# A change to a kernel

A Trainium2 kernel in raw Bass. Each change is traced through the code before it is run; then its result is given, and at the end why.

## The inputs

From the reference program:

~~~python
D_MODEL = 1024
BATCH = 1
SEQ = 512
DEPTH = 2
N_MIXERS = 2
N_CONV_LAYERS = (DEPTH + 1) // 2
N_SGU_LAYERS = DEPTH // 2
CONV_WIDTH = 3
SGU_WIDTH = 2 * D_MODEL
SGU_HEADS = 8
SGU_HEAD_DIM = SGU_WIDTH // SGU_HEADS
CHUNK = 128
N_EXPERTS = 16
N_GROUPS = 4
EXPERTS_PER_GROUP = N_EXPERTS // N_GROUPS
TOP_K = 2
EXPERT_FF = D_MODEL // 2
DEEPNORM_ALPHA = (2 * DEPTH) ** 0.25
DEEPNORM_BETA = (8 * DEPTH) ** -0.25
LN_EPS = 1e-5
kernel_name = 'hybrid_conv_sgu_grouped_moe_deepnorm'
_drawn_inputs = setup_inputs
def setup_inputs(seed: int = 0) -> dict:
    key = jax.random.key(seed)
    ks = jax.random.split(key, 20)
    f32 = jnp.float32
    D, E, F = D_MODEL, N_EXPERTS, EXPERT_FF
    nrm = lambda k, shape, scale: jax.random.normal(k, shape, f32) * scale
    return {
        'x': nrm(ks[0], (BATCH, SEQ, D), 1.0),
        'a_w_in': nrm(ks[1], (N_CONV_LAYERS, D, 3 * D), D ** -0.5),
        'a_conv_w': nrm(ks[2], (N_CONV_LAYERS, CONV_WIDTH, D), CONV_WIDTH ** -0.5),
        'a_w_out': nrm(ks[3], (N_CONV_LAYERS, D, D), D ** -0.5 * DEEPNORM_BETA),
        'b_w_in': nrm(ks[4], (N_SGU_LAYERS, D, 2 * SGU_WIDTH), D ** -0.5),
        'b_ln_g': 1.0 + nrm(ks[5], (N_SGU_LAYERS, SGU_WIDTH), 0.02),
        'b_ln_b': nrm(ks[6], (N_SGU_LAYERS, SGU_WIDTH), 0.02),
        'b_ws': nrm(ks[7], (N_SGU_LAYERS, SGU_HEADS, CHUNK, CHUNK), CHUNK ** -0.5),
        'b_bs': 1.0 + nrm(ks[8], (N_SGU_LAYERS, SGU_HEADS, CHUNK), 0.1),
        'b_w_out': nrm(ks[9], (N_SGU_LAYERS, SGU_WIDTH, D), SGU_WIDTH ** -0.5 * DEEPNORM_BETA),
        'router_w': nrm(ks[10], (D, E), D ** -0.5),
        'router_bias': nrm(ks[11], (E,), 0.01),
        'moe_w_gate': nrm(ks[12], (DEPTH, E, D, F), D ** -0.5),
        'moe_w_up': nrm(ks[13], (DEPTH, E, D, F), D ** -0.5),
        'moe_w_down': nrm(ks[14], (DEPTH, E, F, D), F ** -0.5 * DEEPNORM_BETA),
        'ln_mix_g': 1.0 + nrm(ks[15], (DEPTH, D), 0.02),
        'ln_mix_b': nrm(ks[16], (DEPTH, D), 0.02),
        'ln_ffn_g': 1.0 + nrm(ks[17], (DEPTH, D), 0.02),
        'ln_ffn_b': nrm(ks[18], (DEPTH, D), 0.02),
    }
def setup_inputs(seed=0):
    import zlib
    import numpy as np
    out = dict(_drawn_inputs(seed))
    spreads = {}
    factors = {'b_ln_g': 3.956, 'b_ln_b': 5.588}
    for name, (base, spread) in spreads.items():
        noise = np.random.default_rng([zlib.crc32(name.encode()), seed]).standard_normal(out[name].shape)
        drawn = base * np.exp(spread * noise) if base else spread * noise
        out[name] = __import__('jax').numpy.asarray(drawn.astype(out[name].dtype))
    for name, factor in factors.items():
        out[name] = (out[name] * factor).astype(out[name].dtype)
    return out
~~~

## The kernel

This version passes the check below. Parts that the changes do not touch are left out, as marked.

~~~python
import concourse.bass as bass
from concourse import mybir
from contextlib import ExitStack
F32 = mybir.dt.float32
F32R = mybir.dt.float32r
BF16 = mybir.dt.bfloat16
I32 = mybir.dt.int32
ALU = mybir.AluOpType
ACT = mybir.ActivationFunctionType
AX = mybir.AxisListType
P = 128
D = 1024
S = 512
NT = S // P
KD = D // P
BANK = 512
E = 16
T = 112
TILES = -(-S // T)
G = 4
F = 512
KF = F // P
SGU = 2048
NC = SGU // P
# ... lines 25 to 27 left out
KB = 1024
UN = 1024
RING = 8
# ... lines 31 to 33 left out
GU, DN = KD, KF
EU = GU + DN
MOE = [OUT0 + KD, 0]
U0 = MOE[0] + E * EU
V0 = U0 + NC
SO0 = V0 + 16
MOE[1] = SO0 + 16
UNITS = MOE[1] + E * EU
def gu0(layer, e):
    return MOE[layer] + (0 if e == 0 else GU + EU * (e - 1))
def dn0(layer, e):
    return MOE[layer] + (GU + EU * e + GU if e < E - 1 else GU + EU * e)
# ... lines 46 to 48 left out
RAW_ORDER = [slot_of(MOE[0] + k) for k in range(RING)] + [RING + k for k in range(MORE)]
def layer_of(n):
    return next((l for l in (0, 1) if MOE[l] <= n < MOE[l] + E * EU), None)
def raw_slot(n):
    return slot_of(n) if layer_of(n) is None else RAW_ORDER[(n - MOE[layer_of(n)]) % len(RAW_ORDER)]
def last_users(slot):
    last, out = {}, []
    for n in range(UNITS):
        out.append(last.get(slot(n)))
# ... lines 58 to 76 stand in the diff
    for n in range(0, UNITS, 2):
        seen[raw_slot(n) // 2] += 1
        out += [seen[raw_slot(n) // 2]] * 2
    return out
PAIRS = pair_count()
def at(count, n, step, i):
    if isinstance(i, int):
        return count[n + step * i]
    return i * (count[n + step] - count[n]) + count[n]
class Chain:
    def __init__(self, eng, sem):
        self.eng, self.sem, self.n, self.i, self.per = eng, sem, 0, 0, 0
# ... lines 89 to 91 left out
    def sync(self):
        self.eng.wait_ge(self.sem, self.n if isinstance(self.i, int) else self.i * self.per + self.n)
# ... lines 94 to 96 left out
    def enter(self, i, per):
        self.i, self.per, self.start = i, per, self.n
    def leave(self, turns):
        assert self.n - self.start == self.per, (self.n - self.start, self.per)
        self.i, self.n = 0, self.start + self.per * turns
# ... lines 102 to 105 left out
def hybrid_decoder(nc, x, x_t, w_dense0, w_moe, w_dense1, conv_w, router_w, router_bias,
                   w_s, b_s, v_gain, v_bias, ln_par, out):
    ctx = ExitStack()
    with ctx:
        base = -(-nc.sbuf_base // 64) * 64
        top = [base]
        def place(name, shape, dt, offset=None):
            size = 2 if dt == BF16 else 4
            for d in shape[1:]:
                size *= d
            if offset is None:
                offset = top[0]
                top[0] += -(-size // 32) * 32
                assert top[0] <= nc.sbuf_usable_end, (name, top[0], nc.sbuf_usable_end)
            else:
                offset += zone
            return nc.alloc_sbuf_tensor_at(name, shape, dt, offset=offset)
        raw = place("raw", [P, RING, UN], F32)
        hi = place("hi", [P, RING, UN], F32R)
        lo = place("lo", [P, RING, UN], F32R)
# ... lines 126 to 129 left out
        xT_lo = place("xT_lo", [P, KD, S], F32R, 16 * KB)
        xT_raw = place("xT_raw", [P, KD, S], F32, 32 * KB)
        bz_hi = place("bz_hi", [P, KD, S], F32R, 32 * KB)
        bz_lo = place("bz_lo", [P, KD, S], F32R, 48 * KB)
        cgate = place("cgate", [P, S], F32, 64 * KB)
        ch = place("ch", [P, 2 + S], F32, 66 * KB)
        z = place("z", [P, S], F32, 69 * KB)
        U = place("U", [P, NC, S], F32, 32 * KB)
        V = place("V", [P, NC, NT, P], F32, 64 * KB)
        g2_hi = place("g2_hi", [P, NC // 2, S], F32R, 32 * KB)
        g2_lo = place("g2_lo", [P, NC // 2, S], F32R, 64 * KB)
        xTt = [place(f"xTt{l}", [P, KD, P], F32, o) for l, o in ((0, 8 * KB), (1, 56 * KB))]
        mix_par = [place(f"mix_par{l}", [P, 2, D], F32, o) for l, o in ((0, 72 * KB), (1, 48 * KB))]
        ffn_par = [place(f"ffn_par{l}", [P, 2, D], F32, o) for l, o in ((0, 72 * KB), (1, 40 * KB))]
        raw_more = [place(f"raw_more{l}", [P, MORE, UN], F32, o) for l, o in ((0, 40 * KB), (1, 64 * KB))]
        xg = place("xg", [P, 2, D], F32, 8 * KB)
        xgT_hi = place("xgT_hi", [P, KD, P], F32R, 16 * KB)
        xgT_lo = place("xgT_lo", [P, KD, P], F32R, 20 * KB)
        sgate = place("sgate", [P, F], F32, 24 * KB)
        hid = place("hid", [P, F], F32, 26 * KB)
        hT_hi = place("hT_hi", [P, KF, P], F32R, 28 * KB)
        hT_lo = place("hT_lo", [P, KF, P], F32R, 30 * KB)
        y = place("y", [P, 2, D], F32, 32 * KB)
        w_over = [place(f"w_over{l}", [P, 2, 2 * UN], F32, o) for l, o in ((0, 40 * KB), (1, 48 * KB))]
        y_over = place("y_over", [P, D], F32, 4 * KB)
        x_over = place("x_over", [P, KD, P], F32, 64 * KB)
        h_over = place("h_over", [P, KF, P], F32, 68 * KB)
        ident = place("ident", [P, P], F32)
        ones_f = place("ones_f", [P, P], F32, 68 * KB + 256)
# ... lines 159 to 202 left out
        def scratch(layer):
            at_ = 70 * KB if layer == 0 else wcT_at - zone
            out = {}
            for name, shape, dt in (
# ... lines 207 to 217 left out
                    ("gates", [P, NT, E], F32),
# ... lines 219 to 222 left out
                if name == "by_slot" and layer == 0:
                    at_ = 60 * KB
# ... lines 225 to 229 left out
        ps = ctx.enter_context(nc.psum_tensor("ps", [P, 8, BANK], F32))
        x_rows = nc.dram_tensor("x_rows", [S, D], F32)
        x_mid = nc.dram_tensor("x_mid", [S, D], F32)
        y_rows = [nc.dram_tensor(f"y_rows{l}", [2 * S, D], F32) for l in (0, 1)]
        def sem(name):
            return ctx.enter_context(nc.semaphore(name))
# ... lines 236 to 242 stand in the diff
        small_in = sem("small_in")
        ws_in = sem("ws_in")
        par_in = sem("par_in")
        consts = sem("consts")
# ... lines 247 to 281 left out
        xgT_lo_ready = sem("xgT_lo_ready")
        silu_ready = sem("silu_ready")
        hid_ready = sem("hid_ready")
        hT_ready = sem("hT_ready")
        hT_hi_ready = sem("hT_hi_ready")
        hT_lo_ready = sem("hT_lo_ready")
        y_copied = sem("y_copied")
# ... lines 289 to 309 left out
        sg_ready = sem("sg_ready")
        sg_taken = sem("sg_taken")
        g_hi_ready = sem("g_hi_ready")
        g_lo_ready = sem("g_lo_ready")
# ... lines 314 to 329 stand in the diff
                return raw[:, s:s + count, :]
            return raw_more[layer_of(n)][:, s - RING:s - RING + count, :]
        def flat(slots_):
            return slots_.rearrange("p u n -> p (u n)")
        def split_hi(act, n, step=0, i=0):
            s = slot_of(n)
            if n % 2 == 0:
                act.wait_ge(raw_in[raw_slot(n) // 2], at(PAIRS, n, step, i) * 16)
# ... lines 338 to 348 stand in the diff
            return nc.tensor.matmul(out_, a_lo, b_hi, start=False, stop=last)
        TRB = (2, 0)
        TRF = (2, 4, 2, 2)
        LGB = (4, 2)
# ... lines 353 to 356 left out
        def tile_of(t, j):
            return t[:, j, :] if isinstance(j, int) else t[:, bass.ds(j, 1), :].rearrange("p a s -> p (a s)")
# ... lines 359 to 362 left out
        def slots_hot(eng, out_, pos, t):
            return eng.tensor_tensor(out_[:, :, :], iota_s[:, None, :].to_broadcast([P, E, P]),
# ... lines 365 to 391 left out
        def wait_rows_out(eng, layer):
            for b in range(2):
                eng.wait_ge(y_out[b], 16 * (E // 2) * (layer + 1))
        def slots(banks):
            return banks.rearrange("p b (k s) -> p (b k) s", s=P)[:, :, 0:T]
# ... lines 397 to 408 left out
        def heavy(eng, layer):
            eng.wait_ge(most_ready, layer + 1)
            return eng.value_load(most[0:1, layer:layer + 1], min_val=0, max_val=S)
        def overflow_pool(pool, layer, spare):
            o, load = over[layer], heavy(pool, layer)
            chain = Chain(pool, o.pool)
            def expert(turn, e):
# ... lines 416 to 418 left out
                dst = odx[:, e:e + 1] if isinstance(e, int) else odx[:, bass.ds(e, 1)]
                chain.step(nc.gpsimd.tensor_copy(out_col[:, 0:1], dst))
                used = q * EP
                if not isinstance(e, int):
                    pool.reg_mov(spare, used)
                    used = spare
# ... lines 425 to 434 left out
                if not isinstance(e, int):
                    pool.reg_mov(spare, over_)
                    over_ = spare
                wait_rows_out(pool, layer)
                scatter(pool, layer, y_over[0:T, :], out_col[0:T, 0:1]).then_inc(o.out, 16)
                pool.wait_ge(o.out, over_)
            for turn in range(1, TILES):
# ... lines 442 to 448 stand in the diff
                        expert(turn, i + 1)
                    chain.leave(E - 1)
        def overflow_dve(dve, layer):
            o, load = over[layer], heavy(dve, layer)
            chain = Chain(dve, o.dve)
            for turn in range(1, TILES):
                q0 = E * (turn - 1)
                with dve.If(load > T * turn):
                    dve.wait_ge(hT_lo_ready, E * (layer + 1))
                    dve.wait_ge(gates_done, layer + 1)
                    chain.step(nc.vector.tensor_scalar(scr[layer]["place_"][:, :, :], posm[:, :, :], float(T * turn), None,
                                                       ALU.subtract))
# ... lines 461 to 468 left out
                    dve.wait_ge(y_copied, E * (layer + 1))
# ... lines 470 to 474 left out
                    with dve.Fori(0, E) as e:
                        dve.wait_ge(o.silu, e + (q0 + 1))
                        nc.vector.tensor_tensor(hid[0:T, :], sgate[0:T, :], ps[0:T, 1, :], ALU.mult).then_inc(o.hid, 1)
                    dve.wait_ge(o.out, 16 * (q0 + E))
        def overflow_act(act, layer):
            o, load = over[layer], heavy(act, layer)
            def expert(turn, e):
                q = e + E * (turn - 1)
                act.wait_ge(o.tr, q + 1)
                nc.scalar.activation(x_over[:, :, 0:T], slots(ps[:, 5:7, :]), ACT.Copy).then_inc(o.xo, 1)
                act.wait_ge(o.used, q * EP + GU // 2)
                nc.scalar.activation(sgate[0:T, :], ps[0:T, 0, :], ACT.Silu).then_inc(o.silu, 1)
                act.wait_ge(o.hT, q + 1)
                nc.scalar.activation(h_over[:, :, 0:T], slots(ps[:, 4:5, :]), ACT.Copy).then_inc(o.hTo, 1)
# ... lines 489 to 491 left out
                weight = slot_gate[0:T, e:e + 1] if isinstance(e, int) else slot_gate[0:T, bass.ds(e, 1)]
                nc.scalar.activation(y_over[0:T, :], ps[0:T, 2:4, :].rearrange("p b n -> p (b n)"), ACT.Copy,
                                     scale=weight).then_inc(o.yo, 1)
# ... lines 495 to 500 left out
        def overflow_pe(pe, layer, sum_by_slot):
            o, load = over[layer], heavy(pe, layer)
            def expert(turn, e):
# ... lines 504 to 510 left out
                for k in range(EP):
# ... lines 512 to 521 left out
                    for u in range(2):
                        r = 2 * k + u
                        for h in range(2):
                            cols = slice(u * UN + h * BANK, u * UN + (h + 1) * BANK)
                            if r < GU:
                                ins = nc.tensor.matmul(ps[0:T, h, :], x_over[:, r, 0:T], w_over[layer][:, k % 2, cols],
                                                       start=(r == 0), stop=(r == GU - 1))
                            else:
                                ins = nc.tensor.matmul(ps[0:T, 2 + h, :], h_over[:, r - GU, 0:T], w_over[layer][:, k % 2, cols],
                                                       start=(r == GU), stop=(r == EU - 1))
                    ins.then_inc(o.used, 1)
            for turn in range(1, TILES):
                with pe.If(load > T * turn):
# ... lines 535 to 537 left out
                    pe.wait_ge(y_copied, E * (layer + 1))
                    pe.wait_ge(hT_lo_ready, E * (layer + 1))
                    expert(turn, 0)
                    with pe.Fori(0, E - 1) as i:
# ... lines 542 to 548 stand in the diff
            def load_pair(n, src, step=0, i=0):
# ... lines 550 to 563 stand in the diff
                  .then_inc(xt_in[c], 16)
                if c == 0:
                    load_pair(0, w_dense0[0, :, :])
            for m in (1, 2):
                load_pair(2 * m, w_dense0[m, :, :])
            with sp.Fori(0, 3) as i:
                for m in range(3):
                    load_pair(CRING + 2 * m, pair_of(w_dense0, 3 + m, i, 3), CRING, i)
            sp.dma_start(X[:, :, :], x.rearrange("(t p) d -> p t d", p=P)).then_inc(x_in, 16)
            for m in range(12, 16):
                load_pair(2 * m, w_dense0[m, :, :])
            def experts(layer):
                def expert_pair(c, i, k):
                    e = plus(c, i)
                    return w_moe[layer, e if isinstance(e, int) else sp.snap(e), k, :, :]
                def turn(e, i=0):
                    step = 0 if isinstance(i, int) else 2 * EU
                    for k in range(GU // 2):
                        load_pair(gu0(layer, e + 1) + 2 * k, expert_pair(e + 1, i, k), step, i)
                    for k in range(DN // 2):
                        load_pair(dn0(layer, e) + 2 * k, expert_pair(e, i, GU // 2 + k), step, i)
                for k in range(GU // 2):
                    load_pair(gu0(layer, 0) + 2 * k, w_moe[layer, 0, k, :, :])
                turn(0)
                turn(1)
                with sp.Fori(0, 6) as i:
                    turn(2, i)
                    turn(3, i)
                turn(14)
                for k in range(DN // 2):
# ... lines 594 to 601 stand in the diff
                    sp.dma_start(Y[layer][0][:, t, :], y_rows[layer][t * P:(t + 1) * P, :]).then_inc(first_in[t], 16)
                sp.wait_ge(y_out[1], 16 * 8 * (layer + 1))
                for t in range(NT):
                    sp.dma_start(Y[layer][1][:, t, :], y_rows[layer][S + t * P:S + (t + 1) * P, :]) \
                      .then_inc(second_in[t], 16)
            experts(0)
            for k in range(4):
                load_pair(U0 + 2 * k, w_dense1[k, :, :])
            sums(0)
            with sp.Fori(0, 5) as i:
                for m in range(4):
                    load_pair(U0 + 8 + 2 * m, pair_of(w_dense1, 4 + m, i, 4), RING, i)
# ... lines 614 to 616 left out
        def _(pool):
            chain = Chain(pool, pool_step)
            spare = pool.alloc_register("spare")
# ... lines 620 to 640 left out
            chain.post(nc.gpsimd.tensor_copy(no_row[:, 0:1], iota_i[:, 0:1]))
            chain.step(nc.gpsimd.iota(iota_i[:, 1:2], pattern=[[0, 1]], base=-S, channel_multiplier=-1))
            nc.gpsimd.tensor_copy(no_row[:, 1:2], iota_i[:, 1:2]).then_inc(consts, 1)
# ... lines 644 to 703 stand in the diff
            overflow_pool(pool, 0, spare)
            for t in range(NT):
                pool.wait_ge(second_in[t], 16)
            pool.dma_start(bsb[:, :, :].rearrange("p h i -> p (h i)"), b_s.partition_broadcast(P)).then_inc(bs_in, 16)
            experts(1)
            overflow_pool(pool, 1, spare)
# ... lines 710 to 714 left out
        def _(act):
            preloads = Chain(act, act_step)
            def copy(o, i_):
                return nc.scalar.activation(o, i_, ACT.Copy)
# ... lines 719 to 723 left out
            for c in range(4):
                act.wait_ge(xt_in[c], 16)
                copy(xT_hi[:, 2 * c:2 * c + 2, :], xT_raw[:, 2 * c:2 * c + 2, :]).then_inc(xt_hi, 1)
# ... lines 727 to 734 left out
            def conv_tile(c, i, ahead):
# ... lines 736 to 741 left out
                copy(cgate[:, :], ps[:, 3 * (c % 2) + 1, :]).then_inc(c_ready, 1)
                split_hi(act, ahead[-1], CRING, i)
                act.wait_ge(bz_ready, j + 1)
                copy(tile_of(bz_hi, j), z[:, :]).then_inc(bz_hi_ready, 1)
# ... lines 746 to 756 left out
            def params(layer, which, dst):
                for k in range(2):
                    act.dma_start(dst[:, k, :], ln_par[layer, which, k, :].partition_broadcast(P)).then_inc(par_in, 16)
# ... lines 760 to 808 left out
            def experts(layer):
                m0 = E * layer
                def x_hi(c, i=0):
                    act.wait_ge(xgT_ready, plus(c + m0 + 1, i))
                    copy(xgT_hi[:, :, 0:T], slots(ps[:, 5:7, :])).then_inc(xgT_hi_ready, 1)
                def silu(c, step=0, i=0):
                    act.wait_ge(unit_used, at(INDEX, gu0(layer, c) + GU - 1, step, i) + 1)
                    if c + m0:
                        act.wait_ge(hid_ready, plus(c + m0, i))
                    nc.scalar.activation(sgate[0:T, :], ps[0:T, 0, :], ACT.Silu).then_inc(silu_ready, 1)
# ... lines 819 to 825 stand in the diff
                        act.wait_ge(y_out[c % 2], plus(16 * ((c + m0) // 2), i, 16))
# ... lines 827 to 848 stand in the diff
                params(layer, 1, ffn_par[layer])
                for k in range(GU - 1):
                    split_hi(act, gu0(layer, 1) + k)
                silu(0)
                x_hi(1)
                split_hi(act, gu0(layer, 1) + GU - 1)
                h_hi(0)
                turn(0)
                turn(1)
# ... lines 858 to 865 stand in the diff
            def finish(layer, t):
                if layer == 1 and t < NT - 1:
                    act.wait_ge(normed_p, t + 1)
# ... lines 869 to 874 left out
                for h in range(2):
                    act.wait_ge(tr_ready, TR_FFN + 2 * t + h + 1)
                    copy(xT_hi[:, 4 * h:4 * h + 4, t * P:(t + 1) * P],
                         ps[:, TRF[t] + h, :].rearrange("p (k s) -> p k s", k=4)).then_inc(xt_hi, 1)
            def combine(layer):
                preload(ACT.Sqrt)
                nc.scalar.activation(warm[:, :], eps[:, :], ACT.Copy).then_inc(over_done, 1)
                root(8 * layer + 4, 0)
                def scale(t):
                    act.wait_ge(rooted, t + 1)
                    nc.scalar.activation(X[:, t, :], X[:, t, :], ACT.Copy, scale=rstd[:, t:t + 1]).then_inc(scaled, 1)
# ... lines 886 to 905 left out
            with act.Fori(0, 2) as i:
                for a in range(8):
                    act.wait_ge(unit_used, plus(U0 + a + 1, i, 8))
# ... lines 909 to 927 left out
            for js in V_PARTS:
                for t in (2, 3):
                    nc.scalar.activation(V[:, js, t, :], V[:, js, t, :], ACT.Identity, scale=rstd[:, t:t + 1],
                                         bias=nmr[:, t:t + 1]).then_inc(v_normed_a, 1)
            for j in range(NC):
                act.wait_ge(g_ready, j + 1)
                copy(gated(j)[0], U[:, j, :]).then_inc(g_hi_ready, 1)
                if j % 2:
                    split_hi(act, SO0 + 4 + (j - 1) // 2)
# ... lines 937 to 939 left out
            for n in range(12, 16):
                split_hi(act, SO0 + n)
# ... lines 942 to 944 left out
            combine(1)
            act.wait_ge(out_done, 16 * NT)
        @block.vector
# ... lines 948 to 955 stand in the diff
                                        xT_hi[:, 2 * c:2 * c + 2, :], ALU.subtract).then_inc(xt_lo, 1)
                if c == 0:
                    own_lo(0)
            for n in range(1, CRING):
                own_lo(n)
# ... lines 961 to 963 left out
            def conv_tile(c, i, ahead):
                j = plus(c, i)
                for n in ahead[:-1]:
                    own_lo(n, CRING, i)
# ... lines 968 to 970 left out
                bank = 3 * (c % 2)
                chain.step(nc.vector.tensor_tensor(ch[:, 2:2 + S], cgate[:, :], ps[:, bank + 2, :], ALU.mult))
                tap = lambda k: cw[:, j:j + 1, k] if isinstance(j, int) else cw[:, bass.ds(j, 1), k]
# ... lines 974 to 977 left out
                nc.vector.tensor_tensor(z[:, :], z[:, :], ps[:, bank, :], ALU.mult).then_inc(bz_ready, 1)
# ... lines 979 to 1009 left out
            def mix_norm(layer, t):
                if t < NT - 1:
                    dve.wait_ge(mix_ready, (NT - 1) * layer + t + 1)
                else:
                    dve.wait_ge(unit_used, gu0(layer, 0))
                if layer == 0:
                    dve.wait_ge(x_in, 16)
                    b = (6, 0)[t % 2]
                    cols, src = slice(0, D), ps[:, b:b + 2, :].rearrange("p b n -> p (b n)")
                else:
                    cols, src = slice(BANK, D), ps[:, 4 + t, :]
# ... lines 1021 to 1063 left out
            def route_gates(layer):
# ... lines 1065 to 1067 left out
                gates, gsum = scr[layer]["gates"], scr[layer]["gsum"]
# ... lines 1069 to 1080 left out
                for part in (4, 5):
                    chain.step(nc.vector.tensor_copy(tok_par[:, :, :, part], gates[:, :, :]))
                    chain.step(nc.vector.tensor_tensor(gates[:, :, :], gates[:, :, :], tok_par[:, :, :, part], ALU.subtract))
                nc.vector.tensor_copy(tok_par[:, :, :, 6], gates[:, :, :]).then_inc(gates_done, 1)
# ... lines 1085 to 1090 left out
            def norm_and_route(layer):
                mix_norm(layer, 0)
                for t in range(1, NT):
                    mix_norm(layer, t)
# ... lines 1095 to 1103 stand in the diff
                    dve.wait_ge(xgT_hi_ready, plus(c + m0 + 1, i))
                    nc.vector.tensor_tensor(xgT_lo[:, :, 0:T], slots(ps[:, 5:7, :]), xgT_hi[:, :, 0:T], ALU.subtract) \
                             .then_inc(xgT_lo_ready, 1)
                def hidden(c, i=0):
                    dve.wait_ge(silu_ready, plus(c + m0 + 1, i))
                    if c + m0:
                        dve.wait_ge(hT_ready, plus(c + m0, i))
                    nc.vector.tensor_tensor(hid[0:T, :], sgate[0:T, :], ps[0:T, 1, :], ALU.mult).then_inc(hid_ready, 1)
                def h_lo(c, i=0):
# ... lines 1113 to 1133 stand in the diff
                    own_lo(gu0(layer, 1) + k)
                hidden(0)
                x_lo(1)
                own_lo(gu0(layer, 1) + GU - 1)
                h_lo(0)
                turn(0, gates=True)
                turn(1)
# ... lines 1141 to 1147 stand in the diff
            def combine(layer):
                def x_lo(t):
                    for h in range(2):
                        dve.wait_ge(xt_hi, 4 + 2 * t + h + 1)
                        dst = slice(4 * h, 4 * h + 4), slice(t * P, (t + 1) * P)
                        nc.vector.tensor_tensor(xT_lo[:, dst[0], dst[1]],
                                                ps[:, TRF[t] + h, :].rearrange("p (k s) -> p k s", k=4),
                                                xT_hi[:, dst[0], dst[1]], ALU.subtract).then_inc(xt_lo, 1)
# ... lines 1156 to 1158 left out
                def first(t):
# ... lines 1160 to 1163 left out
                def second(t):
                    norm(8 * layer + 4 + t, t, ffn_par[layer], 2 + 2 * layer, last_step=layer == 0 or t == NT - 1)
                first(0)
# ... lines 1167 to 1208 left out
            for js in V_PARTS:
                for t in (0, 1):
                    nc.vector.tensor_scalar(V[:, js, t, :], V[:, js, t, :], mv[:, t, 0:1], rstd[:, t:t + 1],
                                            ALU.subtract, ALU.mult).then_inc(v_normed, 1)
            dve.wait_ge(bs_in, 16)
            dve.wait_ge(ws_copied, 2)
            def g_lo(j):
                dve.wait_ge(g_hi_ready, j + 1)
                nc.vector.tensor_tensor(gated(j)[1], U[:, j, :], gated(j)[0], ALU.subtract).then_inc(g_lo_ready, 1)
# ... lines 1218 to 1247 left out
        def _(pe):
# ... lines 1249 to 1279 left out
            def mix(layer, t, between):
# ... lines 1281 to 1285 left out
                for m, (k, h, n) in enumerate(steps):
                    s = slot_of(n)
                    if layer == 0:
# ... lines 1289 to 1296 left out
                        cols, bank = slice(h * BANK, (h + 1) * BANK), (6, 0)[t % 2] + h
                        last_of_unit = h == 1
                        first, last = k == 0, k == KD - 1
                    else:
# ... lines 1301 to 1303 left out
                        cols, bank = slice((k % 2) * BANK, (k % 2 + 1) * BANK), 4 + t
                        last_of_unit = k % 2 == 1
                        first, last = k == 0, k == NC - 1
# ... lines 1307 to 1332 left out
            def positions(layer, t):
                pe.wait_ge(sel_ready, NT * layer + t + 1)
                dst = ps[:, LGB[layer], 160:160 + E]
                for u in range(t):
                    nc.tensor.matmul(dst, ones_b[:, :], sel[:, u, :], start=(u == 0), stop=False)
                nc.tensor.matmul(dst, tri[:, :], sel[:, t, :], start=(t == 0), stop=True).then_inc(pos_ready, 1)
# ... lines 1339 to 1352 left out
            def mix_and_route(layer):
                T = lambda t: lambda: turn_tile(8 * layer + t, t, TRB[layer])
# ... lines 1355 to 1368 left out
            def experts(layer):
                m0 = E * layer
                def turn_x(c, i=0):
                    pe.wait_ge(xg_in[c % 2], plus(16 * ((c + m0) // 2 + 1), i, 16))
                    if c + m0:
                        pe.wait_ge(xgT_lo_ready, plus(c + m0, i))
                    for k in range(KD):
                        ins = nc.tensor.transpose(ps[:, 5 + k // 4, (k % 4) * P:(k % 4) * P + T],
                                                  xg[0:T, c % 2, k * P:(k + 1) * P], ident[0:T, 0:T])
                    ins.then_inc(xgT_ready, 1)
                def gate_up(c, step=0, i=0):
                    pe.wait_ge(xgT_lo_ready, plus(c + m0 + 1, i))
                    if c + m0:
                        pe.wait_ge(hid_ready, plus(c + m0, i))
                    for k in range(GU):
                        n = gu0(layer, c) + k
                        s = slot_of(n)
                        wait_lo(pe, n, step, i)
                        for h in range(2):
                            cols = slice(h * F, (h + 1) * F)
                            ins = passes(ps[0:T, h, :], xgT_hi[:, k, 0:T], xgT_lo[:, k, 0:T], hi[:, s, cols], lo[:, s, cols],
                                         k == 0, k == GU - 1)
                        ins.then_inc(unit_used, 1)
                def turn_h(c, i=0):
                    pe.wait_ge(hid_ready, plus(c + m0 + 1, i))
                    if c + m0:
                        pe.wait_ge(hT_lo_ready, plus(c + m0, i))
                    for k in range(KF):
# ... lines 1397 to 1422 stand in the diff
                gate_up(0)
                turn_x(1)
                turn_h(0)
                turn(0, gates=True)
                turn(1)
# ... lines 1428 to 1435 stand in the diff
            def turned(t):
                if t > 1:
                    pe.wait_ge(xt_lo, 4 + 2 * t)
                turn_tile(4 + t, t, TRF[t])
            def u_tile(a, tok):
                n, s = U0 + a, slot_of(U0 + a)
                wait_lo(pe, n)
                for k in range(KD):
                    w = slice(k * P, (k + 1) * P)
                    ins = passes(ps[:, UB[a % 8], tok], hi[:, s, w], lo[:, s, w], xT_hi[:, k, tok], xT_lo[:, k, tok],
# ... lines 1446 to 1459 left out
            for nb in range(4):
                for m in range(4):
                    n, s = V0 + 4 * nb + m, slot_of(V0 + 4 * nb + m)
                    wait_lo(pe, n)
                    for kk in range(2):
                        k = 2 * m + kk
                        for t in range(NT):
# ... lines 1467 to 1471 left out
                            tok, cols = slice(t * P, (t + 1) * P), slice(kk * BANK, (kk + 1) * BANK)
# ... lines 1473 to 1490 left out
            for m in range(8):
                n, s = SO0 + m, slot_of(SO0 + m)
                wait_lo(pe, n)
                for kk in range(2):
                    k = 2 * m + kk
                    pe.wait_ge(g_lo_ready, k + 1)
                    for t in range(NT):
                        tok, cols = slice(t * P, (t + 1) * P), slice(kk * BANK, (kk + 1) * BANK)
# ... lines 1499 to 1511 left out
def kernel(**inputs):
# ... lines 1513 to 1517 left out
    cols = lambda w: w.reshape(KD, P, -1, P).transpose(2, 1, 0, 3).reshape(-1, P, UN)
# ... lines 1519 to 1524 left out
    gate_up = np.stack([a["moe_w_gate"], a["moe_w_up"]], axis=3)
    gate_up = gate_up.reshape(2, E, GU // 2, 2, P, UN)
    down = a["moe_w_down"].reshape(2, E, DN // 2, 2, P, UN)
# ... lines 1528 to 1553 left out
~~~

## The check

Each version is built for the chip and then run in the instruction-level simulator with its race detector on. The run must end, and the outputs must be finite and agree with the reference within bounds. A version can fail by a data race, a semaphore race, a deadlock, NaN or inf, wrong values, a read of memory that it has not written, or a refusal by the build. The simulator fills memory that was never written with NaN and refuses most reads of bytes that still belong to an earlier tile.

## Change 1, to the kernel above

~~~diff
--- before.py
+++ after.py
@@ -58,19 +58,7 @@
         last[slot(n)] = n
     return out
 BEFORE, RAW_BEFORE = last_users(slot_of), last_users(raw_slot)
-def pool_owned():
-    own = [False] * UNITS
-    for layer in (0, 1):
-        for k in range(5):
-            own[gu0(layer, 0) + k] = True
-        for e in range(1, E):
-            own[gu0(layer, e) + 3] = True
-        for e in range(E):
-            own[dn0(layer, e) + 3] = True
-    return own
-POOL = pool_owned()
-LO_DVE = [sum(not x for x in POOL[:n + 1]) for n in range(UNITS)]
-LO_POOL = [sum(POOL[:n + 1]) for n in range(UNITS)]
+LO = [n + 1 for n in range(UNITS)]
 INDEX = list(range(UNITS))
 def pair_count():
     seen, out = [0] * ((RING + MORE) // 2), []
@@ -236,7 +224,6 @@
         raw_in = [sem(f"raw_in{s}") for s in range((RING + MORE) // 2)]
         hi_ready = sem("hi_ready")
         lo_ready = sem("lo_ready")
-        lo_ready_p = sem("lo_ready_p")
         unit_used = sem("unit_used")
         xt_in = [sem(f"xt_in{c}") for c in range(4)]
         x_in = sem("x_in")
@@ -314,16 +301,8 @@
         nh0_taken = sem("nh0_taken")
         x_back = sem("x_back")
         block = ctx.enter_context(nc.Block())
-        def lo_sem(n):
-            return lo_ready_p if POOL[n] else lo_ready
         def wait_lo(eng, n, step=0, i=0):
-            eng.wait_ge(lo_sem(n), at(LO_POOL if POOL[n] else LO_DVE, n, step, i))
-        def lo_count(eng, n, step, i, reg):
-            value = at(LO_POOL if POOL[n] else LO_DVE, n, step, i)
-            if isinstance(value, int):
-                return value
-            eng.reg_mov(reg, value)
-            return reg
+            eng.wait_ge(lo_ready, at(LO, n, step, i))
         def raw_units(n, count=1):
             s = raw_slot(n)
             if s < RING:
@@ -338,11 +317,10 @@
             if BEFORE[n] is not None:
                 act.wait_ge(unit_used, at(INDEX, BEFORE[n], step, i) + 1)
             nc.scalar.activation(hi[:, s, :], flat(raw_units(n)), ACT.Copy).then_inc(hi_ready, 1)
-        def split_lo(eng, n, step=0, i=0, count=None):
+        def split_lo(eng, n, step=0, i=0):
             s = slot_of(n)
-            eng.wait_ge(hi_ready, at(INDEX, n, step, i) + 1 if count is None else count)
-            eng.tensor_tensor(lo[:, s, :], flat(raw_units(n)), hi[:, s, :], ALU.subtract) \
-               .then_inc(lo_ready_p if POOL[n] else lo_ready, 1)
+            eng.wait_ge(hi_ready, at(INDEX, n, step, i) + 1)
+            eng.tensor_tensor(lo[:, s, :], flat(raw_units(n)), hi[:, s, :], ALU.subtract).then_inc(lo_ready, 1)
         def passes(out_, a_hi, a_lo, b_hi, b_lo, first, last):
             nc.tensor.matmul(out_, a_hi, b_hi, start=first, stop=False)
             nc.tensor.matmul(out_, a_hi, b_lo, start=False, stop=False)
@@ -442,7 +420,7 @@
                 with pool.If(load > T * turn):
                     pool.wait_ge(xgT_ready, E * (layer + 1))
                     pool.wait_ge(o.idx, turn)
-                    pool.wait_ge(lo_ready, LO_DVE[MOE[layer] + E * EU - 1])
+                    pool.wait_ge(lo_ready, LO[MOE[layer] + E * EU - 1])
                     expert(turn, 0)
                     with pool.Fori(0, E - 1) as i:
                         chain.enter(i, 2)
@@ -542,7 +520,6 @@
                         expert(turn, i + 1)
         @block.sync
         def _(sp):
-            counts = [sp.alloc_register("count0"), sp.alloc_register("count1")]
             def pair_of(w, c, i, k=2):
                 j = plus(c, i, k)
                 return w[j if isinstance(j, int) else sp.snap(j)]
@@ -550,14 +527,7 @@
                 if raw_slot(n) >= RING and n - MOE[layer_of(n)] < len(RAW_ORDER):
                     sp.wait_ge(unit_used, MOE[layer_of(n)])
                 if RAW_BEFORE[n] is not None:
-                    m = RAW_BEFORE[n]
-                    if POOL[m] != POOL[m + 1]:
-                        first = lo_count(sp, m, step, i, counts[0])
-                        second = lo_count(sp, m + 1, step, i, counts[1])
-                        sp.wait_ge(lo_sem(m), first)
-                        sp.wait_ge(lo_sem(m + 1), second)
-                    else:
-                        wait_lo(sp, m + 1, step, i)
+                    wait_lo(sp, RAW_BEFORE[n] + 1, step, i)
                 sp.dma_start(flat(raw_units(n, 2)), src).then_inc(raw_in[raw_slot(n) // 2], 16)
             for c in range(4):
                 sp.dma_start(xT_raw[:, 2 * c:2 * c + 2, :].rearrange("p k s -> p (k s)"), x_t[c, :, :]) \
@@ -594,8 +564,7 @@
                     load_pair(dn0(layer, E - 1) + 2 * k, w_moe[layer, E - 1, GU // 2 + k, :, :])
             def sums(layer):
                 sp.wait_ge(over_done, layer + 1)
-                sp.wait_ge(lo_ready, LO_DVE[MOE[layer] + E * EU - 1])
-                sp.wait_ge(lo_ready_p, LO_POOL[MOE[layer] + E * EU - 1])
+                sp.wait_ge(lo_ready, LO[MOE[layer] + E * EU - 1])
                 sp.wait_ge(y_out[0], 16 * 8 * (layer + 1))
                 sp.wait_ge(y_out[1], 16 * (8 * layer + 7))
                 for t in range(NT):
@@ -644,60 +613,35 @@
             pool.wait_ge(ws_in, 16)
             nc.gpsimd.affine_select(out=bsb[:, :, :], in_=ws_sum[:, :, :], compare_op=ALU.is_ge, fill=0.0,
                                     base=0, pattern=[[0, H], [-1, P]], channel_multiplier=1).then_inc(ws_masked, 1)
-            def fetch(layer, c, i=0, later=None):
+            def fetch(layer, c, i=0):
                 e, b, n = plus(c, i), c % 2, plus(c + E * layer, i)
                 if c + E * layer >= 2:
                     pool.wait_ge(xgT_ready, n - 1)
                     pool.wait_ge(xg_in[b], plus(16 * ((c + E * layer) // 2), i, 16))
                 src = idx[:, e:e + 1] if isinstance(e, int) else idx[:, bass.ds(e, 1)]
                 chain.step(nc.gpsimd.tensor_copy(idx_col[:, b:b + 1], src))
-                if later is not None:
-                    pool.reg_mov(spare, later)
                 pool.wait_ge(xrow_out[0], 16 * (layer + 1))
                 gather(pool, b, b).then_inc(xg_in[b], 16)
-            def add_out(layer, c, i=0, later=None):
+            def add_out(layer, c, i=0):
                 e, b, n = plus(c, i), c % 2, plus(c + E * layer, i)
                 pool.wait_ge(y_copied, n + 1)
                 src = odx[:, e:e + 1] if isinstance(e, int) else odx[:, bass.ds(e, 1)]
                 chain.step(nc.gpsimd.tensor_copy(out_col[:, b:b + 1], src))
-                if later is not None:
-                    pool.reg_mov(spare, later)
                 pool.wait_ge(slot_gate_ready, layer + 1)
                 scatter(pool, layer, y[0:T, b, :], out_col[0:T, b:b + 1]).then_inc(y_out[b], 16)
             def experts(layer):
-                for k in range(GU):
-                    if POOL[gu0(layer, 0) + k]:
-                        split_lo(pool, gu0(layer, 0) + k)
                 for t in range(NT):
                     pool.wait_ge(xrow_out[t], 16 * (layer + 1))
                 pool.wait_ge(idx_ready, layer + 1)
                 for e in range(3):
                     fetch(layer, e)
                 def turn(e, i=0):
-                    g, d = gu0(layer, e + 1) + 3, dn0(layer, e) + 3
-                    if isinstance(i, int):
-                        if e == 0:
-                            split_lo(pool, g)
-                        if e + 3 < E:
-                            fetch(layer, e + 3)
-                        if e:
-                            split_lo(pool, g)
-                            add_out(layer, e - 1)
-                        split_lo(pool, d)
-                    else:
-                        fetch(layer, e + 3, i, later=at(INDEX, g, 2 * EU, i) + 1)
-                        split_lo(pool, g, 2 * EU, i, count=spare)
-                        add_out(layer, e - 1, i, later=at(INDEX, d, 2 * EU, i) + 1)
-                        split_lo(pool, d, 2 * EU, i, count=spare)
-                turn(0)
-                with pool.Fori(0, 6) as i:
-                    chain.enter(i, 4)
-                    turn(1, i)
-                    turn(2, i)
-                chain.leave(6)
-                turn(13)
-                turn(14)
-                split_lo(pool, dn0(layer, E - 1) + 3)
+                    if e + 3 < E:
+                        fetch(layer, e + 3, i)
+                    if e:
+                        add_out(layer, e - 1, i)
+                for e in range(E - 1):
+                    turn(e)
                 add_out(layer, E - 2)
                 add_out(layer, E - 1)
             experts(0)
@@ -819,7 +763,7 @@
                 def h_hi(c, i=0):
                     act.wait_ge(hT_ready, plus(c + m0 + 1, i))
                     copy(hT_hi[:, :, 0:T], slots(ps[:, 4:5, :])).then_inc(hT_hi_ready, 1)
-                def y_copy(c, step=0, i=0):
+                def y_copy(c, step=0, i=0, bank=2):
                     act.wait_ge(unit_used, at(INDEX, dn0(layer, c) + DN - 1, step, i) + 1)
                     e = plus(c, i)
                     if c + m0 >= 2:
@@ -827,22 +771,31 @@
                     if c == 0:
                         act.wait_ge(slot_gate_ready, layer + 1)
                     weight = slot_gate[0:T, e:e + 1] if isinstance(e, int) else slot_gate[0:T, bass.ds(e, 1)]
-                    nc.scalar.activation(y[0:T, c % 2, :], ps[0:T, 2:4, :].rearrange("p b n -> p (b n)"), ACT.Copy,
-                                         scale=weight).then_inc(y_copied, 1)
-                def turn(e, i=0, more_x=True):
+                    nc.scalar.activation(y[0:T, c % 2, :], ps[0:T, bank:bank + 2, :].rearrange("p b n -> p (b n)"),
+                                         ACT.Copy, scale=weight).then_inc(y_copied, 1)
+                def turn(e, i=0):
                     step = 0 if isinstance(i, int) else 2 * EU
                     n0 = gu0(layer, e + 1) + GU
-                    before = GU - 1 if more_x else DN
-                    for k in range(before):
+                    for k in range(GU - 1):
                         split_hi(act, n0 + k, step, i)
                     silu(e + 1, step, i)
-                    if more_x:
-                        x_hi(e + 2, i)
-                    for k in range(before, EU):
-                        if n0 + k < UNITS:
-                            split_hi(act, n0 + k, step, i)
+                    x_hi(e + 2, i)
+                    for k in range(GU - 1, EU):
+                        split_hi(act, n0 + k, step, i)
                     y_copy(e, step, i)
                     h_hi(e + 1, i)
+                def last_turns():
+                    n0 = dn0(layer, E - 2)
+                    for k in range(2 * DN - 1):
+                        split_hi(act, n0 + k)
+                    silu(E - 1)
+                    split_hi(act, n0 + 2 * DN - 1)
+                    h_hi(E - 1)
+                    y_copy(E - 2)
+                    if layer == 0:
+                        for k in range(4):
+                            split_hi(act, U0 + k)
+                    y_copy(E - 1, bank=5)
                 preload(ACT.Silu)
                 x_hi(0)
                 residual(layer, 3)
@@ -858,8 +811,7 @@
                 with act.Fori(0, 6) as i:
                     turn(2, i)
                     turn(3, i)
-                turn(14, more_x=False)
-                y_copy(15)
+                last_turns()
                 if layer == 0:
                     for k in range(4):
                         split_hi(act, U0 + 4 + k)
@@ -948,8 +900,7 @@
         def _(dve):
             chain = Chain(dve, dve_step)
             def own_lo(n, step=0, i=0):
-                if not POOL[n]:
-                    split_lo(dve, n, step, i)
+                split_lo(dve, n, step, i)
             for c in range(4):
                 dve.wait_ge(xt_hi, c + 1)
                 nc.vector.tensor_tensor(xT_lo[:, 2 * c:2 * c + 2, :], xT_raw[:, 2 * c:2 * c + 2, :],
@@ -1095,9 +1046,8 @@
                     route(layer, t - 1)
                 route(layer, NT - 1)
                 route_ids(layer)
-                own_lo(gu0(layer, 0) + 5)
-                own_lo(gu0(layer, 0) + 6)
-                own_lo(gu0(layer, 0) + 7)
+                for k in range(GU):
+                    own_lo(gu0(layer, 0) + k)
             def experts(layer):
                 m0 = E * layer
                 def x_lo(c, i=0):
@@ -1113,21 +1063,28 @@
                     dve.wait_ge(hT_hi_ready, plus(c + m0 + 1, i))
                     nc.vector.tensor_tensor(hT_lo[:, :, 0:T], slots(ps[:, 4:5, :]), hT_hi[:, :, 0:T], ALU.subtract) \
                              .then_inc(hT_lo_ready, 1)
-                def turn(e, i=0, more_x=True, gates=False):
+                def turn(e, i=0, gates=False):
                     step = 0 if isinstance(i, int) else 2 * EU
                     n0 = gu0(layer, e + 1) + GU
-                    before = GU - 1 if more_x else DN
-                    for k in range(before):
+                    for k in range(GU - 1):
                         own_lo(n0 + k, step, i)
                     hidden(e + 1, i)
                     if gates:
                         slot_gates(layer)
-                    if more_x:
-                        x_lo(e + 2, i)
-                    for k in range(before, EU):
-                        if n0 + k < UNITS:
-                            own_lo(n0 + k, step, i)
+                    x_lo(e + 2, i)
+                    for k in range(GU - 1, EU):
+                        own_lo(n0 + k, step, i)
                     h_lo(e + 1, i)
+                def last_turns():
+                    n0 = dn0(layer, E - 2)
+                    for k in range(2 * DN - 1):
+                        own_lo(n0 + k)
+                    hidden(E - 1)
+                    own_lo(n0 + 2 * DN - 1)
+                    h_lo(E - 1)
+                    if layer == 0:
+                        for k in range(4):
+                            own_lo(U0 + k)
                 x_lo(0)
                 route_gates(layer)
                 for k in range(GU - 1):
@@ -1141,7 +1098,7 @@
                 with dve.Fori(0, 6) as i:
                     turn(2, i)
                     turn(3, i)
-                turn(14, more_x=False)
+                last_turns()
                 if layer == 0:
                     for k in range(4):
                         own_lo(U0 + 4 + k)
@@ -1397,26 +1354,25 @@
                         ins = nc.tensor.transpose(ps[:, 4, k * P:k * P + T], hid[0:T, k * P:(k + 1) * P],
                                                   ident[0:T, 0:T])
                     ins.then_inc(hT_ready, 1)
-                def down(c, step=0, i=0):
+                def down(c, step=0, i=0, units=range(DN), bank=2):
                     pe.wait_ge(hT_lo_ready, plus(c + m0 + 1, i))
-                    if c + m0:
+                    if c + m0 and bank == 2:
                         pe.wait_ge(y_copied, plus(c + m0, i))
-                    for k in range(DN):
+                    for k in units:
                         n = dn0(layer, c) + k
                         s = slot_of(n)
                         wait_lo(pe, n, step, i)
                         for h in range(2):
                             cols = slice(h * BANK, (h + 1) * BANK)
-                            ins = passes(ps[0:T, 2 + h, :], hT_hi[:, k, 0:T], hT_lo[:, k, 0:T], hi[:, s, cols], lo[:, s, cols],
+                            ins = passes(ps[0:T, bank + h, :], hT_hi[:, k, 0:T], hT_lo[:, k, 0:T], hi[:, s, cols], lo[:, s, cols],
                                          k == 0, k == DN - 1)
                         ins.then_inc(unit_used, 1)
-                def turn(e, i=0, more_x=True, gates=False):
+                def turn(e, i=0, gates=False):
                     step = 0 if isinstance(i, int) else 2 * EU
                     gate_up(e + 1, step, i)
                     if gates:
                         gates_to_slots(layer)
-                    if more_x:
-                        turn_x(e + 2, i)
+                    turn_x(e + 2, i)
                     down(e, step, i)
                     turn_h(e + 1, i)
                 turn_x(0)
@@ -1428,8 +1384,12 @@
                 with pe.Fori(0, 6) as i:
                     turn(2, i)
                     turn(3, i)
-                turn(14, more_x=False)
-                down(15)
+                gate_up(E - 1)
+                down(E - 2, units=range(0, DN // 2))
+                turn_h(E - 1)
+                down(E - 2, units=range(DN // 2, DN))
+                pe.wait_ge(xgT_lo_ready, E * (layer + 1))
+                down(E - 1, bank=5)
             mix_and_route(0)
             experts(0)
             overflow_pe(pe, 0, sum_by_slot)
~~~

### Trace

1. Hunks in order.
- a: `POOL`, `LO_DVE`, `LO_POOL` go; `LO[n] = n + 1`.
- b, c: `lo_ready_p`, `lo_sem`, `lo_count` go; `wait_lo` waits on `lo_ready`.
- d: `split_lo` always increments `lo_ready`.
- e: `overflow_pool` waits for `LO[last expert unit]`.
- f, g: SP registers go; `load_pair` waits for `RAW_BEFORE[n] + 1` only.
- h: `sums` loses the `lo_ready_p` wait.
- i: pool loses every `split_lo`; its `Fori` is unrolled.
- j: ACT `y_copy` takes `bank`; `last_turns` replaces `turn(14)`, `y_copy(15)`.
- k: DVE splits every unit; its own `last_turns`.
- l: PE `down` takes `units`, `bank`; `down(14)` is cut around `turn_h(15)`; `down(15)` writes PSUM banks 5, 6.

2. Unit numbers, relative to M = `MOE[layer]`. GU = 8, DN = 4, EU = 12. gu0(0) = 0, gu0(1) = 8, dn0(0) = 16, gu0(15) = 176, dn0(14) = 184, dn0(15) = 8 + 180 = 188, end 192. For layer 0, U0 = M + 192; for layer 1, UNITS = M + 192. `slot_of` is left out; with RING = 8, `BEFORE[n]` in this range is read as n − 8.

3. Does `lo_ready` count in unit order? DVE order: gu0(0) 0..7 in `norm_and_route`, 8..14, 15, then `turn(e)` covers 16 + 12e .. 27 + 12e. `turn(13)` ends at 183. `last_turns` covers 184..190, 191, then U0..U0+3 for layer 0, then U0+4..7. The old `turn(14)` covered 184..195 as well, clipped at UNITS. One engine, ascending order, so the value n + 1 means unit n is done. ACT's `split_hi` follows the same sequence, and PE increments `unit_used` for 176..183, 184, 185, 186, 187, 188..191, ascending.

4. SP `load_pair`: one wait for m + 1 covers m, since DVE does m first. `sums` and `overflow_pool` wait for M + 192, the last expert unit's `lo`. Inside the SP loop `at(LO, ...)` is `i * 24 + n + 1`, linear. The counts agree.

5. Removed pool splits and their waits. Pool's five first splits waited on `hi_ready` only; `xrow_out` and `idx_ready` waits stay. DVE now splits units 0..4 after `route_ids`. PE `gate_up(0)` waits on them through `wait_lo`; `mix_norm(layer, 3)` waits `unit_used >= gu0(layer, 0)` = M, which needs no expert unit. If ACT splits `hi` of later units early, their raw loads are gated by `RAW_ORDER`, with `lo` of units that DVE reached earlier or whose `hi` splits stand earlier on ACT; ACT lines 760 to 808 are left out. Units 5..7 were split at this point, and `hi_ready` for 0..4 precedes them, so DVE gains no new blocking wait.

6. Pool unrolled. Order: fetch 0, 1, 2; turn(0) fetch 3; turn(e) fetch e+3, add_out e−1; turn(13) add_out 12; turn(14) add_out 13; add_out 14, 15. Does `idx_col[:, b]` get rewritten under a live gather? `fetch` waits `xg_in[b] >= 16 * (c // 2)`: for c = 3, 16, the gather of expert 1. Does `out_col[:, b]` get rewritten under scatter e−2? `add_out(e)` waits `y_copied >= n + 1`, and `y_copy(e)` waited `y_out[c % 2] >= 16 * ((c + m0) // 2)`: e = 15, layer 0 gives 112, the seven scatters of experts 1..13. `Chain.n` is now a plain integer: 16 + 16 steps a layer. fetch(e+3) needs `xgT_ready >= e + 2`, from `turn_x(e+1)` in PE turn e−1, which does not depend on add_out(e−1).

7. Tail, deadlock question. ACT `split_hi(184..190)` needs `unit_used` through units 176..182, supplied by `gate_up(15)`, which needs `lo` through 183 from DVE `turn(13)`. That DVE turn ends with `h_lo(14)`; its `lo` splits come before. `silu(15)` needs unit 183 used. DVE `hidden(15)` needs `silu_ready` 16 and `hT_ready >= 15`. `split_hi(191)` needs 183 used. PE `down(14, 0..1)` needs `hT_lo_ready >= 15`, `y_copied >= 14` (ACT `turn(13)`), `lo` 184, 185. `turn_h(15)` needs `hid_ready` 16. ACT `h_hi(15)` follows, then `y_copy(14)` needs unit 187 used; PE's second half needs only `lo` 186, 187, done. `split_hi(U0..U0+3)` needs 184..187 used, and raw loads whose predecessors' `lo` lie at or below 191. `down(15)` needs `hT_lo_ready` 16 from `h_lo(15)`, which precedes `own_lo(U0 + k)`. No cycle forms.

8. Split accumulation of banks 2, 3. `turn_h(15)` writes bank 4 between k = 1 and k = 2. The Trainium skill, PSUM — Partial Sum Buffer, states that a transpose or first matmul clears written-bits only in the bank of its output, so banks 2, 3 keep accumulating; `start` is k == 0, `stop` is k == 3.

9. Banks 5, 6 for `down(15)`. Last readers: `x_hi(15)` and `x_lo(15)`. `pe.wait_ge(xgT_lo_ready, E * (layer + 1))` covers `x_lo(15)`, which waited `xgT_hi_ready`. `start=first` at k = 0 resets both banks. `y_copy(15, bank=5)` reads `ps[0:T, 5:7, :]` after unit 191 is used. Next writers: the overflow path waits `y_copied >= 16`; the lines for `turned` and `u_tile` ordering are partly left out, and TRF banks 4, 5 for t = 1 depend on `sums`, which follows `y_out`.

10. `hT_hi` and `hT_lo`. Readers: `down(14)` matmuls read `hT_hi[:, k, 0:T]`, `hT_lo[:, k, 0:T]`, k = 0..3. Writer: `h_hi(15)` does `act.wait_ge(hT_ready, 16 + m0)` then `copy(hT_hi[:, :, 0:T], ...)`, all four k. In the old order `down(e)` preceded `turn_h(e + 1)` on PE, and ACT ran `y_copy(e)`, which waits for the last down unit, before `h_hi(e + 1)`. Now `hT_ready` reaches 16 after only units 184, 185. The second half, k = 2, 3, comes after `turn_h(15)` and waits `hT_lo_ready >= 15`, `y_copied >= 14` and `lo` 186, 187, all met already. ACT's earlier waits reach `unit_used` for unit 183 only; `y_copy(14)`, waiting on 187, now stands after `h_hi(15)`. So ACT's write of expert 15's values into `hT_hi[:, 2:4, :]` and PE's reads of expert 14's `hT_hi[:, 2, :]`, `hT_hi[:, 3, :]` both start once `turn_h(15)` ends, with no semaphore either way. DVE `h_lo(15)` waits only `hT_hi_ready` 16 and overwrites `hT_lo` the same way. `hT_hi` is a single buffer at 28 KB, with no index by expert. This is an unordered write against a read in SBUF.

11. Remaining neighbours. `sgate` and `hid`: `silu(15)` waits `hid_ready` 15, `hidden(15)` waits `hT_ready` 15. `y[:, 1, :]` is guarded by `y_out[1]`. Operands of the new DVE splits are SBUF only, and no space is added.

12. Weighing. Counts, banks and waits close, and no deadlock appears. The fault of step 10 lies on the unconditional path and is first met in the tail of layer 0, on every schedule. Wrong values for expert 14 would follow, but the race detector should stop at the unordered `hT_hi` access before outputs are compared. The forecast is a data race.

Verdict before the run: it fails with a data race (chance of passing: 3 in 100).

### Result

The version failed with a data race.

~~~text
RaceCondition: Single-core race (core 0)
WRITE(hT_hi_78) without proper synchronization with prior op READ(hT_hi_78) which is PE instruction #2301, but this WRITE is only synchronized with PE instructions through #2296.
Prior Instruction I-7372 :  PE Matmult out=[dt.float32@ps_set+1536:[[4096, 112], [1, 512]]] in=[dt.float32r@lo_51_set+512:[[8192, 128], [1, 512]], dt.float32r@hT_hi_78_set+256:[[512, 128], [1, 112]]] start_tensor_calc=False stop_tensor_calc=False tile_size=(128, 128) tile_position=(0, 0) 
Current Instruction I-2719 : ACT Activation wait:S[hT_ready]>=16 out=[dt.float32r@hT_hi_78_set:[[512, 128], [128, 4], [1, 112]]] in=[dt.float32@ps_set+2048:[[4096, 128], [128, 4], [1, 112]], 0, 1, 0] func=ActivationFunctionType.Copy  update:S[hT_hi_ready]++1
Prior Instruction Traceback:
  File
~~~

## Trying a fix

Step 10 found this fault: I-2719 is ACT's `h_hi(15)`, synchronized with PE only through #2296, and I-7372, PE #2301, is `down(14)` reading `hT_hi` in its second half. ACT's write has to wait for unit 187; `h_lo(15)` then inherits that order.

~~~diff
--- before.py
+++ after.py
@@ -791,4 +791,5 @@
                     silu(E - 1)
                     split_hi(act, n0 + 2 * DN - 1)
+                    act.wait_ge(unit_used, dn0(layer, E - 2) + DN)
                     h_hi(E - 1)
                     y_copy(E - 2)
~~~

The wait passes only after unit 187, the last reader of expert 14's `hT_hi` and `hT_lo`; DVE follows through `hT_hi_ready`. PE's second half needs `lo` 186 and 187, whose `hi` splits stand earlier on ACT, so no cycle forms. The count matches the one `y_copy(14)` uses, and no space is added. The remaining risk is a later fault hidden so far, such as a use of bank 5 or 6 on a left-out line. Chance of passing: 86 in 100.

The patched version passed the check.

The run confirms that the one wait closes the race and that no second fault hid behind it under this check; the patched version was not run on a chip. It cures the fault on `hT_hi` and, through `hT_hi_ready`, on `hT_lo`. It gives up the overlap of `h_hi(15)` and `h_lo(15)` with the second half of `down(14)`. Moving `h_hi(E - 1)` below `y_copy(E - 2)` is another possible mend, which was not run.

## Why change 1 failed

The rule comes from the Trainium skill, Trainium Architecture — The Big Picture: engines run in parallel and only semaphores order them. In the kernel before the change `down(e)` preceded `turn_h(e + 1)` on PE, so `hT_ready` covered the reads, and `y_copy(e)` preceded `h_hi(e + 1)` on ACT.

A chip could be harmed too: expert 14's down projection could read expert 15's activations (not run).

The trace in hindsight. The forecast before the run was right, and step 10 decided it. Steps 2, 7 and 10 took `BEFORE[n]` as n − 8 with `slot_of` left out; steps 5 and 9 rested partly on left-out lines. The patched version keeps the `lo_ready` counting, the unrolled pool, the split accumulation and banks 5, 6, so the doubts of steps 5, 7 and 9 close in the simulator.

To carry over. When a producer's signal is moved ahead of, or into the middle of, the previous item's matmuls, list every single-buffered tile that the signal lets another engine overwrite, and check that the remaining instructions of the previous item no longer read it, or that a wait orders the overwrite after their last read.
